# A change to a kernel

A Trainium2 kernel in Tile for eight cores. Each change is traced through the code before it is run; then its result is given, and at the end why.

## The inputs

From the reference program:

~~~python
D_MODEL = 1024
BATCH = 1
SEQ = 512
DEPTH = 2
GRID_W = 64
CTX_LEN = 256
N_MIXERS = 2
N_HEADS = 16
HEAD_DIM = D_MODEL // N_HEADS
NA_KH = 8
NA_KW = 16
SWA_KV_HEADS = 4
SWA_GROUP = N_HEADS // SWA_KV_HEADS
SWA_WINDOW = 128
SWA_BLOCK = 128
D_FF = 4 * D_MODEL
ROPE_BASE = 10000.0
NORM_EPS = 1e-6
NEG_INF = -1e30
N_NA_LAYERS = (DEPTH + 1) // 2
N_SWA_LAYERS = DEPTH // 2
kernel_name = "hybrid_natten_swa_prefix_dit"
_drawn_inputs = setup_float32
def setup_float32(seed: int = 0) -> dict:
    key = jax.random.key(0)
    ks = jax.random.split(key, 24)
    f = jnp.float32
    d = D_MODEL
    kv_w = SWA_KV_HEADS * HEAD_DIM
    def nrm(k, shape, scale):
        return jax.random.normal(k, shape, f) * scale
    return {
        "x": nrm(ks[0], (BATCH, SEQ, d), 1.0),
        "c": nrm(ks[1], (BATCH, d), 1.0),
        "ctx": nrm(ks[2], (BATCH, CTX_LEN, d), 1.0),
        "c_ctx": nrm(ks[3], (d,), 1.0),
        "ada_w": nrm(ks[4], (DEPTH, d, 6 * d), 0.5 * d ** -0.5),
        "ada_b": nrm(ks[5], (DEPTH, 6 * d), 0.02),
        "g_mix": 1.0 + nrm(ks[6], (DEPTH, d), 0.02),
        "g_mlp": 1.0 + nrm(ks[7], (DEPTH, d), 0.02),
        "mlp_w1": nrm(ks[8], (DEPTH, d, D_FF), d ** -0.5),
        "mlp_w2": nrm(ks[9], (DEPTH, D_FF, d), D_FF ** -0.5),
        "na_wqkv": nrm(ks[10], (N_NA_LAYERS, d, 3 * d), d ** -0.5),
        "na_q_gain": 1.0 + nrm(ks[11], (N_NA_LAYERS, HEAD_DIM), 0.02),
        "na_k_gain": 1.0 + nrm(ks[12], (N_NA_LAYERS, HEAD_DIM), 0.02),
        "na_rpb": nrm(ks[13], (N_NA_LAYERS, N_HEADS, 2 * NA_KH - 1, 2 * NA_KW - 1), 0.1),
        "na_wo": nrm(ks[14], (N_NA_LAYERS, d, d), d ** -0.5),
        "swa_wqkv": nrm(ks[15], (N_SWA_LAYERS, d, d + 2 * kv_w), d ** -0.5),
        "swa_q_gain": 1.0 + nrm(ks[16], (N_SWA_LAYERS, HEAD_DIM), 0.02),
        "swa_k_gain": 1.0 + nrm(ks[17], (N_SWA_LAYERS, HEAD_DIM), 0.02),
        "swa_sink": nrm(ks[18], (N_SWA_LAYERS, N_HEADS), 0.5),
        "swa_wo": nrm(ks[19], (N_SWA_LAYERS, d, d), d ** -0.5),
    }
def setup_float32(seed=0):
    import zlib
    import numpy as np
    out = dict(_drawn_inputs(seed))
    spreads = {}
    factors = {'g_mix': 8.0,
     'g_mlp': 4.422,
     'na_q_gain': 8.0,
     'na_k_gain': 8.0,
     'na_rpb': 8.0,
     'swa_q_gain': 8.0,
     'swa_k_gain': 8.0,
     'swa_sink': 8.0}
    for name, (base, spread) in spreads.items():
        noise = np.random.default_rng([zlib.crc32(name.encode()), seed]).standard_normal(out[name].shape)
        drawn = base * np.exp(spread * noise) if base else spread * noise
        out[name] = __import__('jax').numpy.asarray(drawn.astype(out[name].dtype))
    for name, factor in factors.items():
        out[name] = (out[name] * factor).astype(out[name].dtype)
    return out
def setup_inputs():
    return {k: jnp.asarray(v).astype(jnp.bfloat16) for k, v in setup_float32(0).items()}
~~~

## The kernel

This version passes the check below. Parts that the changes do not touch are left out, as marked.

~~~python
import numpy as np
import ml_dtypes
from concourse import mybir
import concourse.bass as bass
BF = mybir.dt.bfloat16
F32 = mybir.dt.float32
FR = mybir.dt.float32r
I32 = mybir.dt.int32
AF = mybir.ActivationFunctionType
ALU = mybir.AluOpType
AX = mybir.AxisListType
G8 = [list(range(8))]
ALL = ("core_a", "core_b", "hbm")
EPS = 1e-6
NEG = -1e30
MAGIC = 1597463007
def input_shard_spec():
    return {
        "c": (None, ALL),
        "c_ctx": (ALL,),
        "ada_w": (None, ALL, None),
        "na_rpb": (None, ALL, None, None),
        "na_wo": (None, None, ALL),
        "swa_wo": (None, None, ALL),
        "swa_sink": (None, ALL),
        "mlp_w1": (None, None, ALL),
        "mlp_w2": (None, ALL, None),
    }
# ... lines 29 to 56 left out
def kernel(tc, ins, outs):
    nc = tc.nc
    V, S, P, T = nc.vector, nc.scalar, nc.gpsimd, nc.tensor
# ... lines 60 to 65 left out
    with ExitStack() as es:
        ET = mybir.EngineType
# ... lines 68 to 73 left out
        def sb(shape, dt, name=None):
            cnt[0] += 1
            return pool.tile(shape, dt, name=name or f"t{cnt[0]}")
        def wk(shape, dt, tag, bufs=2):
            cnt[0] += 1
            return work.tile(shape, dt, name=f"w{cnt[0]}", tag=tag, bufs=bufs)
        def tg(shape, dt, tag):
            cnt[0] += 1
            return pool.tile(shape, dt, name=f"g{cnt[0]}", tag=tag)
        def ps(shape, dt=F32):
            cnt[0] += 1
            return psp.tile(shape, dt, name=f"p{cnt[0]}", tag="ps")
        def psS(dt=F32):
            cnt[0] += 1
            return pss.tile([128, 1024], dt, name=f"s{cnt[0]}", tag="S")
        def after(inst, dep):
            tc.add_manual_dep(inst.ins, dep.ins.name, mybir.DependencyInfo(
                mybir.DependencyClass.Sync, mybir.DependencyReason.DATA), reason="load order")
        def bcast(dst, src, pat, stream, kind="repeat"):
            with tc.collective(replica_groups=G8, shared_outs=[dst], sems=1, stream=stream) as cc:
                (recv,) = cc.sems
                inc = cc.remote_dma_broadcast_einops(dst, src, remote_sem=recv, **{kind: pat})
                return cc.wait_inc(recv, inc, acquire=[dst])
        AGP = "R p f -> S p R f"
        A2AP = "R p S f -> S p R f"
# ... lines 99 to 107 left out
        wq0 = sb([128, 8, 384], BF, "wq0")
# ... lines 109 to 122 left out
        def wq_load(m):
            return nc.sync.dma_start(out=wq0[:, :, m * 128:m * 128 + 128],
                                     in_=ins["na_wqkv"][0].rearrange("(k p) f -> p k f", p=128)[:, :, bass.ds(pid * 128 + m * 1024, 128)])
# ... lines 126 to 156 left out
        X = sb([128, 2, 272], BF, "X")
# ... lines 158 to 170 left out
        def chained(inst):
            after(inst, chain[0])
            chain[0] = inst
        chain[0] = p0g
        chained(nc.sync.dma_start(out=adaw0[:, 2048:4096], in_=ins["ada_w"][0, :, 2048:4096]))
        chained(nc.sync.dma_start(out=adaw0[:, 4096:6144], in_=ins["ada_w"][0, :, 4096:6144]))
        wo, w1, w2 = {}, {}, {}
        def load_layer(i):
            tiles = sb if i == 0 else None
            wo[i] = sb([128, 8, 128], BF)
            w1[i] = sb([128, 8, 512], BF) if i == 0 else tg([128, 8, 512], BF, "whi0")
            w2[i] = sb([128, 4, 1024], BF) if i == 0 else tg([128, 4, 1024], BF, "whi1")
            chained(nc.sync.dma_start(out=wo[i][:], in_=ins["na_wo" if i == 0 else "swa_wo"][0].rearrange("(k p) f -> p k f", p=128)))
            w1v = ins["mlp_w1"][i].rearrange("(k p) f -> p k f", p=128)
            w2v = ins["mlp_w2"][i].rearrange("(k p) f -> p k f", p=128)
            for q in range(2):
                chained(nc.sync.dma_start(out=w1[i][:, q * 4:q * 4 + 4, :], in_=w1v[:, q * 4:q * 4 + 4, :]))
            for q in range(2):
                chained(nc.sync.dma_start(out=w2[i][:, q * 2:q * 2 + 2, :], in_=w2v[:, q * 2:q * 2 + 2, :]))
        load_layer(0)
        uG = {"C": tg([128, 8, 256], BF, "ugC"), "L": tg([128, 8, 512], BF, "ugL")}
        ms0 = {"C": sb([128, 2], F32), "L": sb([128, 4], F32)}
        def x_in(c, key, t0, g, ev):
            pt = psS(BF)
            for e in range(2):
                for j in range(2):
                    T.transpose(pt[:, e * 256 + j * 128:e * 256 + j * 128 + 128], xt[c][:, j, (g * 2 + e) * 128:(g * 2 + e) * 128 + 128], idb)
            dst = uG[key][:, g * 2:g * 2 + 2, t0 * 128:t0 * 128 + 256]
            src = pt[:, 0:512].rearrange("p (e t) -> p e t", e=2)
            if ev is V:
                V.tensor_copy(dst, src)
            else:
                S.copy(dst, src)
        def x_sq(c, key, t0):
            for j in range(2):
                sq = wk([128, 1024], BF, "sq", 1)
                S.activation(sq[:], xt[c][:, j, :], AF.Square, accum_out=ms0[key][:, t0 + j:t0 + j + 1])
        SQ = {}
        def ssq_send(c):
            pq = ps([128, 2])
            for j in range(2):
                T.matmul(pq[:, j:j + 1], SQ[c][:, j * 128:j * 128 + 128], onesc[:], start=True, stop=True)
            own_ = sb([128, 2], F32)
            V.tensor_copy(own_[:], pq[:])
            allq = sb([128, 8, 2], F32)
            bcast(allq[:], own_[:], AGP, "q" + c)
            QQ[c] = allq
        def stats_a(ms, nt, v):
            epsms = sb([128, nt], F32)
            V.tensor_scalar(epsms[:], ms[:], EPS / 1024, EPS * EPS, ALU.mult, ALU.add)
            ln = sb([128, nt], F32)
            S.activation(ln[:], ms[:], AF.Ln, bias=epst[:], scale=1.0 / 1024)
            st2 = sb([128, nt, 2], BF)
            P.memset(st2[:], 0.0)
            S.activation(st2[:, :, v], ln[:], AF.Exp, scale=0.5)
            rstd = sb([128, nt], F32)
            S.activation(rstd[:], ln[:], AF.Exp, scale=-0.5)
            r2 = sb([128, nt], FR)
            S.activation(r2[:], ln[:], AF.Exp, scale=-1.0)
            return dict(nt=nt, rstd=rstd, r2=r2, epsms=epsms, st2=st2)
        def stats_b(st):
            nt = st["nt"]
            pr = psS()
            for j in range(nt):
                T.matmul(pr[0:2, j * 128:j * 128 + 128], st["st2"][:, j, :], idb, start=True, stop=True)
            rows = sb([2, nt * 128], BF)
            S.copy(rows[:], pr[0:2, 0:nt * 128])
            st["rows"] = rows
        def st_a(c):
            ms = sb([128, 2], F32)
            V.tensor_reduce(ms[:], QQ[c][:].rearrange("p r j -> p j r"), AX.X, ALU.add)
            ST[c] = stats_a(ms, 2, VV[c])
        def st_b(c):
            stats_b(ST[c])
        QQ, ST = {}, {}
        VV = {"C": 1, "A": 0, "B": 0}
        sx = {}
        for g in range(4):
            x_in("C", "C", 0, g, V)
        x_sq("C", "C", 0)
        vps = psS(BF)
        T.transpose(vps[:, 0:24], vecA[:], idb[0:24, 0:24])
        vA = sb([128, 24], F32, "vA")
        V.tensor_copy(vA[:], vps[:, 0:24])
        mod0 = sb([128, 2, 8, 2], F32, "mod0")
        V.tensor_reduce(mod0[:].rearrange("p j s v -> p (j s v)"), part0G[:].rearrange("p r f -> p f r"), AX.X, ALU.add)
        V.tensor_tensor(mod0[:], mod0[:], vA[:, 0:16].rearrange("p (j s) -> p j s", j=2).unsqueeze(3).to_broadcast([128, 2, 8, 2]), ALU.add)
        a0 = sb([128, 8, 2], F32, "a0")
        V.scalar_tensor_tensor(a0[:], mod0[:, 1], 1.0, vA[:, 16:24].unsqueeze(2).to_broadcast([128, 8, 2]), ALU.add, ALU.mult)
        sh0 = sb([128, 8, 2], BF, "sh0")
        V.tensor_copy(sh0[:], mod0[:, 0])
        def brow(shG, w, width):
            pb = psS()
            for k in range(8):
                T.matmul(pb[0:2, 0:width], shG[:, k, :], w[:, k, :], start=(k == 0), stop=(k == 7))
            r = sb([2, width], BF)
            S.copy(r[:], pb[0:2, 0:width])
            return r
        whi, wlo = {}, {}
        def fold(v):
            whi[v] = tg([128, 8, 384], BF, f"whi{v}")
            wlo[v] = tg([128, 8, 256], BF, f"wlo{v}")
            for k in range(8):
                if v == 1 and k % 2 == 0:
                    S.activation(whi[v][:, k, :], wq0[:, k, :], AF.Copy, scale=a0[:, k, v:v + 1])
                else:
                    V.tensor_scalar(whi[v][:, k, :], wq0[:, k, :], a0[:, k, v:v + 1], None, ALU.mult)
        def fold_lo(v):
            for k in range(8):
                V.scalar_tensor_tensor(wlo[v][:, k, :], wq0[:, k, 0:256], a0[:, k, v:v + 1], whi[v][:, k, 0:256], ALU.mult, ALU.subtract)
        fold(1)
        fold_lo(1)
        fold(0)
        own = {}
        def own_mods(layer, adaw, js, stream):
            nm = len(js)
            pmS = psS()
            pm = pmS[:, 0:32 * nm].rearrange("p (s m v) -> p s m v", s=8, m=nm)
            for s in range(8):
                for mi, j in enumerate(js):
                    c0 = j * 1024 + s * 128
                    T.matmul(pm[:, s, mi, :], adaw[:, c0:c0 + 128], s4[:], start=True, stop=True)
            part = sb([128, 8, nm * 2], F32)
            V.tensor_reduce(part[:].rearrange("p s (m v) -> p s m v", v=2), pm.rearrange("p s m (e v) -> p s m v e", e=2), AX.X, ALU.add)
            rec = sb([128, 8, nm * 2], F32)
            bcast(rec[:], part[:], A2AP, stream, kind="rearrange")
            return rec
        def own_mods2(layer, rec, js):
            vT = vBT[:]
            nm = len(js)
            md = sb([128, nm, 2], F32)
            V.tensor_reduce(md[:].rearrange("p m v -> p (m v)"), rec[:].rearrange("p r f -> p f r"), AX.X, ALU.add)
            V.tensor_tensor(md[:], md[:], vT[:, layer * 6 + js[0]:layer * 6 + js[-1] + 1].unsqueeze(2).to_broadcast([128, nm, 2]), ALU.add)
            for mi, j in enumerate(js):
                own[layer, j] = md[:, mi, :]
        def amul(layer, j, grow):
            a = sb([128, 2], F32)
            V.tensor_scalar(a[:], own[layer, j], 1.0, vBT[:, grow - 24:grow - 23], ALU.add, ALU.mult)
            return a
        def gather_sh(lst, stream):
            n = len(lst)
            s_ = sb([128, n, 2], F32)
            for i, (l, j) in enumerate(lst):
                V.tensor_copy(s_[:, i, :], own[l, j])
            g = sb([128, 8, n * 2], F32)
            bcast(g[:], s_[:].rearrange("p n v -> p (n v)"), AGP, stream)
            return g
        def gather_sh2(g, n):
            res = []
            for i in range(n):
                b = sb([128, 8, 2], BF)
                V.tensor_copy(b[:], g[:, :, i * 2:i * 2 + 2])
                res.append(b)
            return res
        gqk = sb([128, 1], F32, "gqk")
        vBT = sb([128, 18], F32, "vBT")
        def vec_t():
            vps = psS(BF)
            T.transpose(vps[:, 0:18], vec[:], idb[0:18, 0:18])
            V.tensor_copy(vBT[:], vps[:, 0:18])
            V.scalar_tensor_tensor(gqk[:], vBT[:, 16:17], 0.125, vBT[:, 17:18], ALU.mult, ALU.mult)
        qT = {"C": sb([128, 256], FR, "qTC"), "L": tg([128, 512], FR, "qTL")}
        kT = {"C": tg([128, 256], FR, "kTC"), "L": tg([128, 512], FR, "kTL")}
        Vt = {("C", j): sb([128, 128], BF) for j in range(2)}
        Vt.update({("L", j): sb([128, 128], BF) for j in range(4)})
        Vs = [sb([128, 128], BF) for _ in range(3)]
        def qkv0_hi(c, v, tiles, zs, ks):
            for k in ks:
                for z, j in zip(zs, tiles):
                    T.matmul(z[:], uG[c][:, k, j * 128:j * 128 + 128], whi[v][:, k, :], start=(k == 0), stop=False)
        def qkv0_lo(c, v, tiles, zs, ks):
            for k in ks:
                for z, j in zip(zs, tiles):
                    T.matmul(z[:, 0:256], uG[c][:, k, j * 128:j * 128 + 128], wlo[v][:, k, :], start=False, stop=False)
        def qkv0_b(c, zs, tiles):
            st = sx[c]
            for i, j in enumerate(tiles):
                T.matmul(zs[i][:], st["rows"][:, j * 128:j * 128 + 128], b0[:], start=False, stop=True)
        def qkv0_fin(c, zs, tiles):
            st = sx[c]
            nt = len(tiles)
            ss = wk([128, nt, 4], F32, f"ss{nt}")
            ln = wk([128, nt, 4], F32, f"ln{nt}")
            rq = wk([128, nt * 4], F32, f"rq{nt}")
            for i, j in enumerate(tiles):
                sq = wk([128, 256], F32, "qsq")
                S.activation(sq[:], zs[i][:, 0:256], AF.Square)
                V.tensor_reduce(ss[:, i, :], sq[:].rearrange("p (h d) -> p h d", h=4), AX.X, ALU.add)
            for i, j in enumerate(tiles):
                S.activation(ln[:, i, :], ss[:, i, :], AF.Ln, bias=st["epsms"][:, j:j + 1], scale=1.0 / 64)
            S.activation(rq[:], ln[:].rearrange("p a b -> p (a b)"), AF.Exp, scale=-0.5)
            for i, j in enumerate(tiles):
                S.activation(Vt[c, j][:], zs[i][:, 256:384], AF.Copy, scale=st["rstd"][:, j:j + 1])
            qns = []
            for i, j in enumerate(tiles):
                qn = wk([128, 256], FR, "qn", 4)
                qns.append(qn)
                V.tensor_tensor(qn[:].rearrange("p (h d) -> p h d", h=4), zs[i][:, 0:256].rearrange("p (h d) -> p h d", h=4),
                                rq[:, i * 4:i * 4 + 4].unsqueeze(2).to_broadcast([128, 4, 64]), ALU.mult)
            return qns
        def qkv0_tr(c, qns, tiles):
            for qn, j in zip(qns, tiles):
                pt = psS()
                T.matmul(pt[:, 0:128], qn[:, 0:128], idr[:], start=True, stop=True)
                T.matmul(pt[:, 128:256], qn[:, 128:256], idr[:], start=True, stop=True)
                tok = slice(j * 128, j * 128 + 128)
                S.activation(qT[c][:, tok], pt[:, 0:128], AF.Copy, scale=gqk[:])
                V.tensor_copy(kT[c][:, tok], pt[:, 128:256])
        ucnt = [0]
        class Unit:
            def __init__(self, smm, n, vts, po, hh, post):
                self.smm, self.n, self.vts, self.po, self.hh, self.post = smm, n, vts, po, hh, post
                self.i = ucnt[0]
                ucnt[0] += 1
            def s(self):
                self.sp = psS()
                self.smm(self.sp)
            def mx(self):
                self.nm = wk([128, 1], F32, "nm", 4)
                V.reduce_max(self.nm[:], self.sp[:, 0:self.n], AX.X, negate=True)
                self.pr = wk([128, 641], BF, "pr", 3)
                self.l = wk([128, 1], F32, "l", 4)
                S.activation(self.pr[:, 0:self.n], self.sp[:, 0:self.n], AF.Exp, bias=self.nm[:], accum_out=self.l[:])
            def norm(self):
                w = len(self.vts) * 128
                V.reciprocal(self.l[:], self.l[:])
                self.pn = wk([128, 640], BF, "pn", 3)
                V.tensor_scalar(self.pn[:, 0:w], self.pr[:, 0:w], self.l[:], None, ALU.mult)
            def tr(self):
                w = len(self.vts) * 128
                tp = ps([128, w], BF)
                for t in range(len(self.vts)):
                    T.transpose(tp[:, t * 128:t * 128 + 128], self.pn[:, t * 128:t * 128 + 128], idb)
                self.PT = wk([128, 640], BF, "PT", 3)
                if self.i % 2:
                    S.copy(self.PT[:, 0:w], tp[:])
                else:
                    V.tensor_copy(self.PT[:, 0:w], tp[:])
            def pv(self):
                hh = self.hh
                if hh == 0:
                    self.po.append(ps([128, 128]))
                po = self.po[0]
                for t, vt in enumerate(self.vts):
                    T.matmul(po[hh * 64:hh * 64 + 64, :], vt, self.PT[:, t * 128:t * 128 + 128], start=(t == 0), stop=(t == len(self.vts) - 1))
                if self.post:
                    self.post(po)
        def run_units(us, fills):
            n = len(us)
            us[0].s()
            for i in range(n + 2):
                if i + 1 < n:
                    us[i + 1].s()
                if i < n:
                    us[i].mx()
                if 0 <= i - 2 < n:
                    us[i - 2].pv()
                if 0 <= i - 1 < n:
                    us[i - 1].norm()
                    us[i - 1].tr()
                for f in fills.get(i, ()):
                    f()
        oT = {c: sb([128, 256], BF, "oT" + c) for c in "CAB"}
        oG = {}
        def ag_o(c):
            oG[c] = tg([128, 8, 256], BF, "re" + c)
            bcast(oG[c][:], oT[c][:], AGP, c)
        def ev_o(c, b, last):
            def f(po):
                V.tensor_copy(oT[c][:, b * 128:b * 128 + 128], po[:])
                if last:
                    ag_o(c)
            return f
        def units_ctx():
            us = []
            for b in range(2):
                po = []
                for hh in range(2):
                    hs = slice(hh * 64, hh * 64 + 64)
                    def smm(sp, hs=hs, b=b):
                        T.matmul(sp[:, 0:256], qT["C"][hs, b * 128:b * 128 + 128], kT["C"][hs, :], start=True, stop=True)
                    us.append(Unit(smm, 256, [Vt["C", j][:, hs] for j in range(2)], po, hh, ev_o("C", b, b == 1) if hh else None))
            return us
        def units_lat():
            us = []
            for b in range(4):
                w0 = (0, 64, 192, 256)[b]
                vl = ((Vt["L", 0], Vt["L", 1]), (Vs[0], Vs[1]), (Vs[1], Vs[2]), (Vt["L", 2], Vt["L", 3]))[b]
                po = []
                for hh in range(2):
                    hs = slice(hh * 64, hh * 64 + 64)
                    def smm(sp, hs=hs, b=b, hh=hh, w0=w0):
                        q = qT["L"][hs, b * 128:b * 128 + 128]
                        T.matmul(sp[:, 0:256], rev, Bt[:, hh, (0, 1, 1, 2)[b], :], start=True, stop=False)
                        T.matmul(sp[:, 0:256], q, kT["L"][hs, w0:w0 + 256], start=False, stop=True)
                        T.matmul(sp[:, 256:512], q, kT["C"][hs, :], start=True, stop=True)
                    us.append(Unit(smm, 512, [t[:, hs] for t in (*vl, Vt["C", 0], Vt["C", 1])], po, hh,
                                   ev_o("AB"[b // 2], b % 2, b % 2 == 1) if hh else None))
            return us
        zC = [ps([128, 384]) for _ in range(2)]
        qkv0_hi("C", 1, (0, 1), zC, range(8))
        for g in range(4):
            qkv0_lo("C", 1, (0, 1), zC, (2 * g, 2 * g + 1))
            x_in("A", "L", 0, g, S)
        sx["C"] = stats_a(ms0["C"], 2, 1)
        stats_b(sx["C"])
        b0 = brow(sh0, wq0, 384)
        fold_lo(0)
        zA = [ps([128, 384]) for _ in range(2)]
        for g in range(4):
            qkv0_hi("L", 0, (0, 1), zA, (2 * g, 2 * g + 1))
            if g == 0:
                qkv0_b("C", zC, (0, 1))
                x_sq("A", "L", 0)
            x_in("B", "L", 2, g, V)
        x_sq("B", "L", 2)
        qnC = qkv0_fin("C", zC, (0, 1))
        xTo = {"C": sb([128, 256], BF, "xTC"), "L": sb([128, 512], BF, "xTL")}
        P.dma_start(out=xTo["C"][:].unsqueeze(1), in_=uG["C"][:, bass.ds(ppid, 1), :])
        P.dma_start(out=xTo["L"][:].unsqueeze(1), in_=uG["L"][:, bass.ds(ppid, 1), :])
        qkv0_lo("L", 0, (0, 1), zA, range(8))
        sx["L"] = stats_a(ms0["L"], 4, 0)
        vec_t()
        qkv0_tr("C", qnC, (0, 1))
        stats_b(sx["L"])
        qkv0_b("L", zA, (0, 1))
        qnA = qkv0_fin("L", zA, (0, 1))
        zB = [ps([128, 384]) for _ in range(2)]
        HB = lambda ks: (lambda: qkv0_hi("L", 0, (2, 3), zB, ks))
        LB = lambda ks: (lambda: qkv0_lo("L", 0, (2, 3), zB, ks))
        QB = {}
        def fin_b():
            qkv0_b("L", zB, (2, 3))
            qkv0_tr("L", qnA, (0, 1))
            QB["q"] = qkv0_fin("L", zB, (2, 3))
        def mods_0():
            QB["rec"] = own_mods(0, adaw0, [2, 3, 4, 5], "m")
        Bt = sb([128, 2, 3, 256], BF, "Bt")
        for hh in range(2):
            for t, base in ((0, 16), (1, 8), (2, 0)):
                xv = bass.AP(X[:].tensor, X[:, hh, base:base + 1].offset, [list(X[:].ap[0]), [1, 32], [31, 8]])
                P.tensor_tensor(Bt[:, hh, t, :].rearrange("p (k r) -> p k r", r=8), xv,
                                big[:, 512 + t * 256:768 + t * 256].rearrange("p (k r) -> p k r", r=8), ALU.add)
        a_mlp0, g0, sh_m0 = [None], [None], [None]
        def mods0_a():
            own_mods2(0, QB["rec"], [2, 3, 4, 5])
            a_mlp0[0] = amul(0, 4, 38)
            g0[0] = gather_sh([(0, 3)], "m")
        def mods0_b():
            sh_m0[0] = gather_sh2(g0[0], 1)[0]
        run_units(units_ctx(), {
            0: [HB(range(0, 4))],
            1: [HB(range(4, 8)), LB(range(0, 2))],
            2: [LB(range(2, 8))],
            3: [fin_b, mods_0],
            5: [lambda: qkv0_tr("L", QB["q"], (2, 3))],
        })
        for i, s in enumerate((64, 192, 320)):
            a, b = s // 128, s // 128 + 1
            P.tensor_copy(Vs[i][0:64, :], Vt["L", a][64:128, :])
            P.tensor_copy(Vs[i][64:128, :], Vt["L", b][0:64, :])
        hin = {"C": xTo["C"][:], "A": xTo["L"][:, 0:256], "B": xTo["L"][:, 256:512]}
        H, HID, PART, REC, T2 = {}, {}, {}, {}, {}
        def send_u(c, hn, a, v, n=256):
            u = tg([128, n], BF, "us" + c)
            S.activation(u[:], hn, AF.Copy, scale=a[:, v:v + 1])
            g = tg([128, 8, n], BF, "ug" + c)
            bcast(g[:], u[:], AGP, c)
            uG[c] = g
            SQ[c] = wk([128, 256], BF, "sqs", 3)
            S.activation(SQ[c][:], hn, AF.Square)
        def wo_u(c, layer, a):
            v = VV[c]
            py = ps([128, 256])
            for r in range(8):
                T.matmul(py[:], wo[layer][:, r, :], oG[c][:, r, :], start=(r == 0), stop=(r == 7))
            hn = sb([128, 256], F32)
            V.scalar_tensor_tensor(hn[:], py[:], own[layer, 2][:, v:v + 1], hin[c], ALU.mult, ALU.add)
            H[c] = hn
            send_u(c, hn[:], a, v)
        PZ = {}
        def mlp1_k(c, layer, ms):
            for m in ms:
                pz = ps([128, 256])
                PZ[c, m] = pz
                ms_ = slice(m * 128, m * 128 + 128)
                for k in range(8):
                    T.matmul(pz[:], w1[layer][:, k, ms_], uG[c][:, k, :], start=(k == 0), stop=False)
        def mlp1_b(c, layer, brows, ms):
            if c not in HID or HID[c][1] != layer:
                HID[c] = (tg([128, 4, 256], BF, "hi" + c), layer)
            hid = HID[c][0]
            for m in ms:
                pz = PZ[c, m]
                T.matmul(pz[:], brows[:, m * 128:m * 128 + 128], ST[c]["rows"][:], start=False, stop=True)
                rl = wk([128, 256], F32, "rl", 3)
                S.activation(rl[:], pz[:], AF.Relu)
                V.tensor_tensor(hid[:, m, :], rl[:], rl[:], ALU.mult)
        def mlp1(c, layer, brows, ms):
            mlp1_k(c, layer, ms)
            mlp1_b(c, layer, brows, ms)
        def mlp2(c, layer, s2s):
            hid = HID[c][0]
            if 0 in s2s:
                PART[c] = tg([128, 8, 256], BF, "ug" + c)
            part = PART[c]
            for s2 in s2s:
                pz = ps([128, 512])
                for e in range(2):
                    s_ = s2 * 2 + e
                    for m in range(4):
                        T.matmul(pz[:, e * 256:e * 256 + 256], w2[layer][:, m, s_ * 128:s_ * 128 + 128], hid[:, m, :], start=(m == 0), stop=(m == 3))
                dst = part[:, s2 * 2:s2 * 2 + 2, :].rearrange("p s f -> p (s f)")
                if s2 % 2:
                    V.tensor_copy(dst, pz[:])
                else:
                    S.copy(dst, pz[:])
        def a2a(c, layer):
            rec = tg([128, 8, 256], BF, "re" + c)
            bcast(rec[:], PART[c][:], A2AP, c, kind="rearrange")
            REC[c] = rec
            pr2 = psS()
            for j in range(2):
                T.matmul(pr2[:, j * 128:j * 128 + 128], ST[c]["r2"][:, j:j + 1].to_broadcast([128, 128]), idr[:], start=True, stop=True)
            t2 = tg([128, 256], F32, "t2" + c)
            S.activation(t2[:], pr2[:, 0:256], AF.Copy, scale=own[layer, 5][:, VV[c]:VV[c] + 1])
            T2[c] = t2
        def red(c):
            py = ps([128, 256])
            for r in range(8):
                T.matmul(py[:], idb, REC[c][:, r, :], start=(r == 0), stop=(r == 7))
            tmp = wk([128, 256], F32, "rt", 3)
            V.tensor_tensor(tmp[:], py[:], T2[c][:], ALU.mult)
            return tmp
        bm = {}
        def bm0():
            bm[0] = brow(sh_m0[0], w1[0], 512)
        run_units(units_lat(), {
            1: [mods0_a],
            2: [mods0_b, lambda: wo_u("C", 0, a_mlp0[0])],
            3: [bm0],
            4: [lambda: ssq_send("C")],
            5: [lambda: mlp1_k("C", 0, (0,))],
            6: [lambda: mlp1_k("C", 0, (1,))],
            7: [lambda: st_a("C"), lambda: st_b("C"), lambda: mlp1_b("C", 0, bm[0], (0, 1))],
            8: [lambda: mlp1("C", 0, bm[0], (2,)), lambda: wo_u("A", 0, a_mlp0[0])],
            9: [lambda: mlp1("C", 0, bm[0], (3,)), lambda: ssq_send("A")],
        })
        a_mlp0 = a_mlp0[0]
        adaw1 = tg([128, 6144], BF, "adaw")
        wq1 = tg([128, 8, 256], BF, "wlo1")
        for q in range(3):
            chained(nc.sync.dma_start(out=adaw1[:, q * 2048:q * 2048 + 2048], in_=ins["ada_w"][1, :, q * 2048:q * 2048 + 2048]))
        wv = ins["swa_wqkv"][0].rearrange("(k p) f -> p k f", p=128)
        chained(nc.sync.dma_start(out=wq1[:, :, 0:128], in_=wv[:, :, bass.ds(pid * 128, 128)]))
        nc.sync.dma_start(out=wq1[:, :, 128:192], in_=wv[:, :, bass.ds((pid // 2) * 64 + 1024, 64)])
        nc.sync.dma_start(out=wq1[:, :, 192:256], in_=wv[:, :, bass.ds((pid // 2) * 64 + 1280, 64)])
        load_layer(1)
        mlp2("C", 0, (0, 1))
        st_a("A")
        mlp2("C", 0, (2, 3))
        a2a("C", 0)
        wo_u("B", 0, a_mlp0)
        st_b("A")
        mlp1("A", 0, bm[0], (0, 1))
        ssq_send("B")
        mlp1("A", 0, bm[0], (2, 3))
        gbq = sb([128, 2, 64], F32, "gbq")
        P.tensor_scalar(gbq[:, 0, :], gb[:, 0, :], 0.125, None, ALU.mult)
        P.tensor_copy(gbq[:, 1, :], gb[:, 1, :])
        rA = sb([128, 4, 3, 64], F32, "rA")
        rB = sb([128, 4, 3, 64], F32, "rB")
        gsw = gbq[:].rearrange("p g (a s f) -> p g a s f", a=2, s=2)
        for j in range(4):
            for h_ in range(3):
                P.tensor_tensor(rA[:, j, h_], gbq[:, h_ // 2], rope[:, 0, j], ALU.mult)
                for s_ in range(2):
                    P.tensor_tensor(rB[:, j, h_].rearrange("p (a s f) -> p a s f", a=2, s=2)[:, :, s_, :],
                                    gsw[:, h_ // 2, :, 1 - s_, :],
                                    rope[:, 1, j].rearrange("p (a s f) -> p a s f", a=2, s=2)[:, :, s_, :], ALU.mult)
        h1 = sb([128, 512], F32, "h1")
        h1v = h1[:].rearrange("p (r c) -> p r c", r=8)
        def h_next(c, ci):
            t_ = red(c)
            hn = wk([128, 256], F32, "hn1")
            V.tensor_tensor(hn[:], t_[:], H[c][:], ALU.add)
            send_u(c, hn[:], a_mix1, 0)
            P.tensor_copy(h1v[:, :, ci * 32:ci * 32 + 32], hn[:].rearrange("p (c r) -> p r c", r=8))
        mlp2("A", 0, (0, 1))
        st_a("B")
        tC = red("C")
        hC = sb([128, 256], F32, "hC1")
        V.tensor_tensor(hC[:], tC[:], H["C"][:], ALU.add)
        rec1 = own_mods(1, adaw1, [0, 1, 2, 3, 4, 5], "m")
        mlp2("A", 0, (2, 3))
        a2a("A", 0)
        st_b("B")
        mlp1("B", 0, bm[0], (0, 1))
        own_mods2(1, rec1, [0, 1, 2, 3, 4, 5])
        a_mix1 = amul(1, 1, 37)
        a_mlp1 = amul(1, 4, 39)
        g1 = gather_sh([(1, 0), (1, 3)], "m")
        send_u("C", hC[:], a_mix1, 1)
        mlp1("B", 0, bm[0], (2, 3))
        ssq_send("C")
        h_next("A", 0)
        sh_q1, sh_m1 = gather_sh2(g1, 2)
        b_q1 = brow(sh_q1, wq1, 256)
        mlp2("B", 0, (0, 1))
        st_a("C")
        ssq_send("A")
        mlp2("B", 0, (2, 3))
        a2a("B", 0)
        q1T = tg([128, 512], FR, "qTL")
        k1T = tg([128, 512], FR, "kTL")
        v1T = sb([64, 512], BF, "v1T")
        kcT = tg([128, 256], FR, "kTC")
        V1 = sb([128, 4, 64], BF, "V1")
        Vc = [sb([128, 64], BF) for _ in range(2)]
        ZC, FC = [], {}
        def qkv1c_mm():
            for j in range(2):
                z = ps([128, 128])
                ZC.append(z)
                tok = slice(j * 128, j * 128 + 128)
                for k in range(8):
                    T.matmul(z[:], uG["C"][:, k, tok], wq1[:, k, 128:256], start=(k == 0), stop=False)
                T.matmul(z[:], ST["C"]["rows"][:, tok], b_q1[:, 128:256], start=False, stop=True)
        def qkv1c_fin():
            stC = ST["C"]
            ssc = wk([128, 2], F32, "ssc")
            rq = wk([128, 2], F32, "rqc")
            for j in range(2):
                sq = wk([128, 64], F32, "csq")
                S.activation(sq[:], ZC[j][:, 0:64], AF.Square, accum_out=ssc[:, j:j + 1])
            for j in range(2):
                S.activation(ssc[:, j:j + 1], ssc[:, j:j + 1], AF.Ln, bias=stC["epsms"][:, j:j + 1], scale=1.0 / 64)
            S.activation(rq[:], ssc[:], AF.Exp, scale=-0.5)
            for j in range(2):
                S.activation(Vc[j][:], ZC[j][:, 64:128], AF.Copy, scale=stC["rstd"][:, j:j + 1])
            kns = []
            for j in range(2):
                kn = wk([128, 2, 64], FR, "kn")
                V.scalar_tensor_tensor(kn[:], ZC[j][:, 0:64].unsqueeze(1).to_broadcast([128, 2, 64]), rq[:, j:j + 1],
                                       gbq[:, 1, :].unsqueeze(1).to_broadcast([128, 2, 64]), ALU.mult, ALU.mult)
                kns.append(kn)
            FC["kn"] = kns
        def qkv1c_tr():
            pt = psS()
            for j in range(2):
                T.matmul(pt[:, j * 128:j * 128 + 128], FC["kn"][j][:].rearrange("p a d -> p (a d)"), idr[:], start=True, stop=True)
            V.tensor_copy(kcT[:], pt[:, 0:256])
        ZS, FQ = {}, {}
        def qkv1_mm(c):
            ZS[c] = []
            for j in range(2):
                z = ps([128, 256])
                ZS[c].append(z)
                tok = slice(j * 128, j * 128 + 128)
                for k in range(8):
                    T.matmul(z[:], uG[c][:, k, tok], wq1[:, k, :], start=(k == 0), stop=False)
        def qkv1_fin(c, ci):
            st, zs = ST[c], ZS[c]
            ss = wk([128, 2, 3], F32, "ss1")
            ln = wk([128, 2, 3], F32, "ln1")
            rq = wk([128, 6], F32, "rq1")
            vvs, qks = [], []
            for j in range(2):
                z = zs[j]
                T.matmul(z[:], st["rows"][:, j * 128:j * 128 + 128], b_q1[:], start=False, stop=True)
                sq = wk([128, 192], F32, "qsq1")
                S.activation(sq[:], z[:, 0:192], AF.Square)
                V.tensor_reduce(ss[:, j, :], sq[:].rearrange("p (h d) -> p h d", h=3), AX.X, ALU.add)
            for j in range(2):
                S.activation(ln[:, j, :], ss[:, j, :], AF.Ln, bias=st["epsms"][:, j:j + 1], scale=1.0 / 64)
            S.activation(rq[:], ln[:].rearrange("p a b -> p (a b)"), AF.Exp, scale=-0.5)
            for j in range(2):
                vv = wk([128, 64], BF, "vv", 4)
                S.activation(vv[:], zs[j][:, 192:256], AF.Copy, scale=st["rstd"][:, j:j + 1])
                vvs.append(vv)
            sw = lambda ap, s_: ap.rearrange("p h (a s f) -> p (h a) s f", a=2, s=2)[:, :, s_, :]
            qns, t1s, t2s = [], [], []
            for j in range(2):
                jj = ci * 2 + j
                qn = wk([128, 3, 64], F32, "qn1")
                V.tensor_tensor(qn[:], zs[j][:, 0:192].rearrange("p (h d) -> p h d", h=3),
                                rq[:, j * 3:j * 3 + 3].unsqueeze(2).to_broadcast([128, 3, 64]), ALU.mult)
                t2 = wk([128, 3, 64], F32, "rt2")
                for s_ in range(2):
                    P.tensor_tensor(sw(t2[:], s_), sw(qn[:], 1 - s_), sw(rB[:, jj], s_), ALU.mult)
                qns.append(qn)
                t2s.append(t2)
            for j in range(2):
                t1 = wk([128, 3, 64], F32, "rt1")
                V.tensor_tensor(t1[:], qns[j][:], rA[:, ci * 2 + j], ALU.mult)
                t1s.append(t1)
            for j in range(2):
                qk = wk([128, 4, 64], FR, "qk1")
                t1, t2 = t1s[j], t2s[j]
                V.tensor_tensor(qk[:, 0:2], t1[:, 0:2], t2[:, 0:2], ALU.add)
                V.tensor_tensor(qk[:, 2:4], t1[:, 2:3].to_broadcast([128, 2, 64]), t2[:, 2:3].to_broadcast([128, 2, 64]), ALU.add)
                qks.append(qk)
            FQ[c] = (qks, vvs)
        def qkv1_tr(c, ci):
            qks, vvs = FQ[c]
            pt = psS()
            pv_ = psS(BF)
            for j in range(2):
                qkf = qks[j][:].rearrange("p a d -> p (a d)")
                T.matmul(pt[:, j * 128:j * 128 + 128], qkf[:, 0:128], idr[:], start=True, stop=True)
                T.matmul(pt[:, 512 + j * 128:512 + j * 128 + 128], qkf[:, 128:256], idr[:], start=True, stop=True)
                T.transpose(pv_[0:64, j * 128:j * 128 + 128], vvs[j][:], idb)
            nat = lambda ap: ap.rearrange("p (r c) -> p r c", r=8)[:, :, ci * 32:ci * 32 + 32]
            src = lambda ap: ap.rearrange("p (c r) -> p r c", r=8)
            S.copy(nat(q1T[:]), src(pt[:, 0:256]))
            V.tensor_copy(nat(k1T[:]), src(pt[:, 512:768]))
            S.copy(nat(v1T[:]), src(pv_[0:64, 0:256]))
        st_b("C")
        qkv1c_mm()
        qkv1_mm("A")
        qkv1c_fin()
        h_next("B", 1)
        st_a("A")
        st_b("A")
        qkv1c_tr()
        qkv1_fin("A", 0)
        ssq_send("B")
        b_m1 = brow(sh_m1, w1[1], 512)
        qkv1_mm("B")
        qkv1_tr("A", 0)
        st_a("B")
        st_b("B")
        qkv1_fin("B", 1)
        qkv1_tr("B", 1)
        pt = ps([128, 4, 64], BF)
        for t in range(4):
            T.transpose(pt[:, t, :], v1T[:, t * 128:t * 128 + 128], idb[0:64, 0:64])
        V.tensor_copy(V1[:], pt[:])
        hin = {"A": h1[:, 0:256], "B": h1[:, 256:512]}
        oT = {"A": sb([128, 256], BF, "o1A"), "B": sb([128, 256], BF, "o1B")}
        def units1(js):
            us = []
            for j in js:
                lo, hi = max(0, j - 1), min(3, j + 1)
                w = (hi - lo + 1) * 128
                po = []
                for hh in range(2):
                    hs = slice(hh * 64, hh * 64 + 64)
                    def smm(sp, hs=hs, j=j, hh=hh, lo=lo, hi=hi, w=w):
                        q = q1T[hs, j * 128:j * 128 + 128]
                        T.matmul(sp[:, 0:w], q, k1T[hs, lo * 128:hi * 128 + 128], start=True, stop=False)
                        if j > 0:
                            T.matmul(sp[:, 0:128], idb, mlo, start=False, stop=(j == 3))
                        if j < 3:
                            T.matmul(sp[:, w - 128:w], idb, mup, start=False, stop=True)
                        if w == 384:
                            T.matmul(sp[:, 384:512], q, kcT[hs, 0:128], start=True, stop=True)
                            T.matmul(sp[:, 512:640], q, kcT[hs, 128:256], start=True, stop=True)
                        else:
                            T.matmul(sp[:, w:w + 256], q, kcT[hs, :], start=True, stop=True)
                        T.matmul(sp[:, w + 256:w + 257], onesr[:], sinkr[:, hh:hh + 1], start=True, stop=True)
                    vts = [V1[:, t, :] for t in range(lo, hi + 1)] + [Vc[0][:], Vc[1][:]]
                    us.append(Unit(smm, w + 257, vts, po, hh, ev_o("AB"[j // 2], j % 2, j % 2 == 1) if hh else None))
            return us
        run_units(units1((0, 1, 2, 3)), {
            7: [lambda: wo_u("A", 1, a_mlp1)],
            9: [lambda: ssq_send("A")],
        })
        mlp1_k("A", 1, (0, 1))
        st_a("A")
        st_b("A")
        mlp1_b("A", 1, b_m1, (0, 1))
        wo_u("B", 1, a_mlp1)
        mlp1("A", 1, b_m1, (2, 3))
        ssq_send("B")
        mlp2("A", 1, (0, 1))
        st_a("B")
        mlp2("A", 1, (2, 3))
        a2a("A", 1)
        st_b("B")
        mlp1("B", 1, b_m1, (0, 1))
        mlp1("B", 1, b_m1, (2, 3))
        def final(c, ci):
            t_ = red(c)
            hf = sb([128, 256], BF)
            V.tensor_tensor(hf[:], t_[:], H[c][:], ALU.add)
            pt = ps([128, 256], BF)
            for j in range(2):
                T.transpose(pt[:, j * 128:j * 128 + 128], hf[:, j * 128:j * 128 + 128], idb)
            fin = sb([128, 2, 128], BF)
            V.tensor_copy(fin[:].rearrange("p j f -> p (j f)"), pt[:])
            fg = tg([128, 2, 8, 128], BF, ("wlo0", "ugC")[ci])
            bcast(fg[:], fin[:], "R p j f -> S p j R f", c)
            nc.sync.dma_start(out=out[0, ci * 256:ci * 256 + 256, :].rearrange("(j p) f -> p j f", p=128),
                              in_=fg[:].rearrange("p j r f -> p j (r f)"))
# ... lines 866 to 871 left out
~~~

## The check

Each version is built for the chip and then run in the instruction-level simulator with its race detector on. The run must end, and the outputs must be finite and agree with the reference within bounds. A version can fail by a data race, a semaphore race, a deadlock, NaN or inf, wrong values, a read of memory that it has not written, or a refusal by the build. The simulator fills memory that was never written with NaN and refuses most reads of bytes that still belong to an earlier tile. Tile gives a tile its slot at its first write; tiles of one tag take their slots in the order in which the code first writes them, while other ready work may be reordered; a deadlock over slots is found when the kernel is built. The race detector takes semaphore waits and drains, with what follows from them, as order. Queue order serves between TensorE's matmuls and transposes, except in the row-tile case below; on another engine it does not order a compute instruction's write after an earlier compute instruction's read, whatever the distance. It also counts as data races, when nothing orders them, two engines on one PSUM bank and 32-partition quadrant, reads included; two matmuls from different row tiles of one tiling mode into one bank and quadrant; and two Pool instructions in which different Q7 cores both read or both write the same 16 partitions, the cores being counted from each operand's start partition. A wait on an engine's compute instruction covers its earlier compute instructions. Most reads of SBUF or PSUM bytes last written under another tensor's name are refused, padding included.

## Change 1, to the kernel above

~~~diff
--- before.py
+++ after.py
@@ -210,11 +210,13 @@
             pq = ps([128, 2])
             for j in range(2):
                 T.matmul(pq[:, j:j + 1], SQ[c][:, j * 128:j * 128 + 128], onesc[:], start=True, stop=True)
-            own_ = sb([128, 2], F32)
-            V.tensor_copy(own_[:], pq[:])
-            allq = sb([128, 8, 2], F32)
-            bcast(allq[:], own_[:], AGP, "q" + c)
-            QQ[c] = allq
+            def post():
+                own_ = sb([128, 2], F32)
+                V.tensor_copy(own_[:], pq[:])
+                allq = sb([128, 8, 2], F32)
+                bcast(allq[:], own_[:], AGP, "q" + c)
+                QQ[c] = allq
+            return post
         def stats_a(ms, nt, v):
             epsms = sb([128, nt], F32)
             V.tensor_scalar(epsms[:], ms[:], EPS / 1024, EPS * EPS, ALU.mult, ALU.add)
@@ -234,14 +236,14 @@
             for j in range(nt):
                 T.matmul(pr[0:2, j * 128:j * 128 + 128], st["st2"][:, j, :], idb, start=True, stop=True)
             rows = sb([2, nt * 128], BF)
-            S.copy(rows[:], pr[0:2, 0:nt * 128])
             st["rows"] = rows
+            return lambda: S.copy(rows[:], pr[0:2, 0:nt * 128])
         def st_a(c):
             ms = sb([128, 2], F32)
             V.tensor_reduce(ms[:], QQ[c][:].rearrange("p r j -> p j r"), AX.X, ALU.add)
             ST[c] = stats_a(ms, 2, VV[c])
         def st_b(c):
-            stats_b(ST[c])
+            return stats_b(ST[c])
         QQ, ST = {}, {}
         VV = {"C": 1, "A": 0, "B": 0}
         sx = {}
@@ -264,8 +266,11 @@
             for k in range(8):
                 T.matmul(pb[0:2, 0:width], shG[:, k, :], w[:, k, :], start=(k == 0), stop=(k == 7))
             r = sb([2, width], BF)
-            S.copy(r[:], pb[0:2, 0:width])
-            return r
+            return r, lambda: S.copy(r[:], pb[0:2, 0:width])
+        def do(f):
+            p = f()
+            if p:
+                p()
         whi, wlo = {}, {}
         def fold(v):
             whi[v] = tg([128, 8, 384], BF, f"whi{v}")
@@ -413,11 +418,10 @@
                 po = self.po[0]
                 for t, vt in enumerate(self.vts):
                     T.matmul(po[hh * 64:hh * 64 + 64, :], vt, self.PT[:, t * 128:t * 128 + 128], start=(t == 0), stop=(t == len(self.vts) - 1))
-                if self.post:
-                    self.post(po)
         def run_units(us, fills):
             n = len(us)
             us[0].s()
+            later = []
             for i in range(n + 2):
                 if i + 1 < n:
                     us[i + 1].s()
@@ -428,8 +432,13 @@
                 if 0 <= i - 1 < n:
                     us[i - 1].norm()
                     us[i - 1].tr()
-                for f in fills.get(i, ()):
-                    f()
+                if 0 <= i - 2 < n and us[i - 2].post:
+                    us[i - 2].post(us[i - 2].po[0])
+                for p in later:
+                    p()
+                later = [p for p in [f() for f in fills.get(i, ())] if p]
+            for p in later:
+                p()
         oT = {c: sb([128, 256], BF, "oT" + c) for c in "CAB"}
         oG = {}
         def ag_o(c):
@@ -473,8 +482,9 @@
             qkv0_lo("C", 1, (0, 1), zC, (2 * g, 2 * g + 1))
             x_in("A", "L", 0, g, S)
         sx["C"] = stats_a(ms0["C"], 2, 1)
-        stats_b(sx["C"])
-        b0 = brow(sh0, wq0, 384)
+        do(lambda: stats_b(sx["C"]))
+        b0, cp = brow(sh0, wq0, 384)
+        cp()
         fold_lo(0)
         zA = [ps([128, 384]) for _ in range(2)]
         for g in range(4):
@@ -492,7 +502,7 @@
         sx["L"] = stats_a(ms0["L"], 4, 0)
         vec_t()
         qkv0_tr("C", qnC, (0, 1))
-        stats_b(sx["L"])
+        do(lambda: stats_b(sx["L"]))
         qkv0_b("L", zA, (0, 1))
         qnA = qkv0_fin("L", zA, (0, 1))
         zB = [ps([128, 384]) for _ in range(2)]
@@ -544,10 +554,12 @@
             py = ps([128, 256])
             for r in range(8):
                 T.matmul(py[:], wo[layer][:, r, :], oG[c][:, r, :], start=(r == 0), stop=(r == 7))
-            hn = sb([128, 256], F32)
-            V.scalar_tensor_tensor(hn[:], py[:], own[layer, 2][:, v:v + 1], hin[c], ALU.mult, ALU.add)
-            H[c] = hn
-            send_u(c, hn[:], a, v)
+            def post():
+                hn = sb([128, 256], F32)
+                V.scalar_tensor_tensor(hn[:], py[:], own[layer, 2][:, v:v + 1], hin[c], ALU.mult, ALU.add)
+                H[c] = hn
+                send_u(c, hn[:], a, v)
+            return post
         PZ = {}
         def mlp1_k(c, layer, ms):
             for m in ms:
@@ -561,14 +573,16 @@
                 HID[c] = (tg([128, 4, 256], BF, "hi" + c), layer)
             hid = HID[c][0]
             for m in ms:
-                pz = PZ[c, m]
-                T.matmul(pz[:], brows[:, m * 128:m * 128 + 128], ST[c]["rows"][:], start=False, stop=True)
-                rl = wk([128, 256], F32, "rl", 3)
-                S.activation(rl[:], pz[:], AF.Relu)
-                V.tensor_tensor(hid[:, m, :], rl[:], rl[:], ALU.mult)
+                T.matmul(PZ[c, m][:], brows[:, m * 128:m * 128 + 128], ST[c]["rows"][:], start=False, stop=True)
+            def post():
+                for m in ms:
+                    rl = wk([128, 256], F32, "rl", 3)
+                    S.activation(rl[:], PZ[c, m][:], AF.Relu)
+                    V.tensor_tensor(hid[:, m, :], rl[:], rl[:], ALU.mult)
+            return post
         def mlp1(c, layer, brows, ms):
             mlp1_k(c, layer, ms)
-            mlp1_b(c, layer, brows, ms)
+            return mlp1_b(c, layer, brows, ms)
         def mlp2(c, layer, s2s):
             hid = HID[c][0]
             if 0 in s2s:
@@ -604,17 +618,18 @@
             return tmp
         bm = {}
         def bm0():
-            bm[0] = brow(sh_m0[0], w1[0], 512)
+            bm[0], cp = brow(sh_m0[0], w1[0], 512)
+            return cp
         run_units(units_lat(), {
             1: [mods0_a],
             2: [mods0_b, lambda: wo_u("C", 0, a_mlp0[0])],
             3: [bm0],
             4: [lambda: ssq_send("C")],
             5: [lambda: mlp1_k("C", 0, (0,))],
-            6: [lambda: mlp1_k("C", 0, (1,))],
-            7: [lambda: st_a("C"), lambda: st_b("C"), lambda: mlp1_b("C", 0, bm[0], (0, 1))],
-            8: [lambda: mlp1("C", 0, bm[0], (2,)), lambda: wo_u("A", 0, a_mlp0[0])],
-            9: [lambda: mlp1("C", 0, bm[0], (3,)), lambda: ssq_send("A")],
+            6: [lambda: st_a("C"), lambda: mlp1_k("C", 0, (1,))],
+            7: [lambda: st_b("C")],
+            8: [lambda: mlp1_b("C", 0, bm[0], (0, 1)), lambda: mlp1("C", 0, bm[0], (2,))],
+            9: [lambda: mlp1("C", 0, bm[0], (3,)), lambda: wo_u("A", 0, a_mlp0[0])],
         })
         a_mlp0 = a_mlp0[0]
         adaw1 = tg([128, 6144], BF, "adaw")
@@ -627,14 +642,15 @@
         nc.sync.dma_start(out=wq1[:, :, 192:256], in_=wv[:, :, bass.ds((pid // 2) * 64 + 1280, 64)])
         load_layer(1)
         mlp2("C", 0, (0, 1))
-        st_a("A")
+        do(lambda: ssq_send("A"))
         mlp2("C", 0, (2, 3))
         a2a("C", 0)
-        wo_u("B", 0, a_mlp0)
-        st_b("A")
-        mlp1("A", 0, bm[0], (0, 1))
-        ssq_send("B")
-        mlp1("A", 0, bm[0], (2, 3))
+        do(lambda: wo_u("B", 0, a_mlp0))
+        st_a("A")
+        do(lambda: st_b("A"))
+        do(lambda: mlp1("A", 0, bm[0], (0, 1)))
+        do(lambda: ssq_send("B"))
+        do(lambda: mlp1("A", 0, bm[0], (2, 3)))
         gbq = sb([128, 2, 64], F32, "gbq")
         P.tensor_scalar(gbq[:, 0, :], gb[:, 0, :], 0.125, None, ALU.mult)
         P.tensor_copy(gbq[:, 1, :], gb[:, 1, :])
@@ -664,21 +680,22 @@
         rec1 = own_mods(1, adaw1, [0, 1, 2, 3, 4, 5], "m")
         mlp2("A", 0, (2, 3))
         a2a("A", 0)
-        st_b("B")
-        mlp1("B", 0, bm[0], (0, 1))
+        do(lambda: st_b("B"))
+        do(lambda: mlp1("B", 0, bm[0], (0, 1)))
         own_mods2(1, rec1, [0, 1, 2, 3, 4, 5])
         a_mix1 = amul(1, 1, 37)
         a_mlp1 = amul(1, 4, 39)
         g1 = gather_sh([(1, 0), (1, 3)], "m")
         send_u("C", hC[:], a_mix1, 1)
-        mlp1("B", 0, bm[0], (2, 3))
-        ssq_send("C")
+        do(lambda: mlp1("B", 0, bm[0], (2, 3)))
+        do(lambda: ssq_send("C"))
         h_next("A", 0)
         sh_q1, sh_m1 = gather_sh2(g1, 2)
-        b_q1 = brow(sh_q1, wq1, 256)
+        b_q1, cp = brow(sh_q1, wq1, 256)
+        cp()
         mlp2("B", 0, (0, 1))
         st_a("C")
-        ssq_send("A")
+        do(lambda: ssq_send("A"))
         mlp2("B", 0, (2, 3))
         a2a("B", 0)
         q1T = tg([128, 512], FR, "qTL")
@@ -785,21 +802,22 @@
             S.copy(nat(q1T[:]), src(pt[:, 0:256]))
             V.tensor_copy(nat(k1T[:]), src(pt[:, 512:768]))
             S.copy(nat(v1T[:]), src(pv_[0:64, 0:256]))
-        st_b("C")
+        do(lambda: st_b("C"))
         qkv1c_mm()
         qkv1_mm("A")
         qkv1c_fin()
         h_next("B", 1)
         st_a("A")
-        st_b("A")
+        do(lambda: st_b("A"))
         qkv1c_tr()
         qkv1_fin("A", 0)
-        ssq_send("B")
-        b_m1 = brow(sh_m1, w1[1], 512)
+        do(lambda: ssq_send("B"))
+        b_m1, cp = brow(sh_m1, w1[1], 512)
+        cp()
         qkv1_mm("B")
         qkv1_tr("A", 0)
         st_a("B")
-        st_b("B")
+        do(lambda: st_b("B"))
         qkv1_fin("B", 1)
         qkv1_tr("B", 1)
         pt = ps([128, 4, 64], BF)
@@ -838,18 +856,18 @@
         })
         mlp1_k("A", 1, (0, 1))
         st_a("A")
-        st_b("A")
-        mlp1_b("A", 1, b_m1, (0, 1))
-        wo_u("B", 1, a_mlp1)
-        mlp1("A", 1, b_m1, (2, 3))
-        ssq_send("B")
+        do(lambda: st_b("A"))
+        do(lambda: mlp1_b("A", 1, b_m1, (0, 1)))
+        do(lambda: wo_u("B", 1, a_mlp1))
+        do(lambda: mlp1("A", 1, b_m1, (2, 3)))
+        do(lambda: ssq_send("B"))
         mlp2("A", 1, (0, 1))
         st_a("B")
         mlp2("A", 1, (2, 3))
         a2a("A", 1)
-        st_b("B")
-        mlp1("B", 1, b_m1, (0, 1))
-        mlp1("B", 1, b_m1, (2, 3))
+        do(lambda: st_b("B"))
+        do(lambda: mlp1("B", 1, b_m1, (0, 1)))
+        do(lambda: mlp1("B", 1, b_m1, (2, 3)))
         def final(c, ci):
             t_ = red(c)
             hf = sb([128, 256], BF)
~~~

### Trace

1. Hunks in the diff's order.
 - `ssq_send`: the matmuls into `pq` (tag "ps") stay; the copy to `own_`, the broadcast on stream "q"+c and `QQ[c]` move into a returned `post`.
 - `stats_b`, `st_b`: the copy PSUM to `rows` (source `pr`, tag "S") becomes a returned lambda.
 - `brow`: returns `(r, copy)`; `do` is added, which runs f and then its post.
 - `Unit.pv`: no longer calls `self.post`. `run_units` calls it after `norm` and `tr` of the next unit, then runs `later`, then the fills.
 - Top-level calls of `stats_b` and `brow` are adapted.
 - `wo_u`: `hn`, `H[c]` and `send_u` move into a post. `mlp1_b`: Relu and square move into a post; `mlp1` returns it.
 - `bm0` returns the copy. The fills of `units_lat` are shifted; `ssq_send("A")` and `st_a("A")` move after the units.
 - The remaining straight-line calls are wrapped in `do`.

2. Are all callers adapted? `brow` has four: `b0, cp`, `bm[0], cp`, `b_q1, cp`, `b_m1, cp`; each unpacks two values, and each copy is run or returned. `stats_b` has `sx["C"]`, `sx["L"]` (both in `do`) and `st_b`. Every straight-line `st_b`, `wo_u`, `ssq_send`, `mlp1` and `mlp1_b` in the printed text is inside `do`, and the rest are fills. Lines 866 to 871 are left out and come after `final`; nothing printed says that they call a changed function. A dropped post is not found.

3. Do the fills return only callables or None? `HB`, `LB`, `fin_b`, `mods_0`, `qkv0_tr`, `mods0_a`, `mods0_b`, `st_a` and `mlp1_k` have no return value, so `if p` drops them. `wo_u`, `ssq_send`, `bm0`, `st_b`, `mlp1` and `mlp1_b` return functions. The last list is run by `for p in later: p()` after the loop.

4. How many PSUM slots exist? From the printed code: `zC` (2) and `zA` (2) are live together, since `qkv0_hi("L", 0, (0, 1), zA, ...)` at g == 0 precedes `qkv0_b("C", zC, ...)`; so "ps" has at least 4 banks. `qkv1_tr` writes `pt` and `pv_` interleaved, so "S" has at least 2 slots of [128,1024] F32, 2 banks each. The Trainium skill's PSUM page gives 8 banks of 2 KiB per partition; 4 + 2*2 = 8, hence exactly 4 "ps" and 2 "S".

5. `units_ctx`, n = 4, trips 0 to 5. `zB` holds two "ps" slots from fill 0 until `fin_b` at fill 3.
 - i=2: `us[0].pv` takes `po` b0, `us[1].tr` takes `tp`: four live.
 - i=3: `us[1].pv` finishes `po` b0; `us[2].tr` needs a slot. Formerly `po` had its reader before this `tr`; now the reader comes after it. Can `tp` starve? The previous `tp` is freed by the copy to `PT` of unit 1, which depends only on its transposes. Live: zB0, zB1, po, tp = 4. It fits. Then `ev_o` frees `po`, and `fin_b` frees `zB`.
 - i=5: `us[3].post` runs `ag_o("C")`, so `oG["C"]` is set before `units_lat`.

6. `units_lat`, n = 8, trips 0 to 9; data order of the deferred pieces.
 - Fill 2: `mods0_b`, then the matmuls of `wo_u("C")` on `oG["C"]`. Its post runs at i=3 and sets `H`, `uG["C"]`, `SQ["C"]`.
 - Fill 3: `bm0` uses `sh_m0[0]` (fill 2); copy at i=4.
 - Fill 4: `ssq_send("C")` reads `SQ["C"]`, set at i=3; post at i=5 sets `QQ["C"]`.
 - Fill 5: `mlp1_k("C", 0, (0,))` reads `uG["C"]`. Fill 6: `st_a("C")` reads `QQ["C"]`. Fill 7: `st_b`, copy to `rows` at i=8 in `later`.
 - Fill 8: `mlp1_b` reads `ST[c]["rows"]`. Would this be before the copy is traced? `for p in later` stands above the line that calls the fills, so the write precedes the read and Tile sees the dependence. `bm[0]` was copied at i=4.
 - Fill 9: `mlp1 (3,)` and `wo_u("A")`; `oG["A"]` came from unit 3's post at i=5. Their posts run after the loop, setting `SQ["A"]` and `hid[:, 3]`.

7. "ps" slots in the same loop, worst trips.
 - i=2/3: `po` b0, `py`, `tp`: three. i=4/5: `po` b1, `pq`, `tp`: three. Fill 5 adds PZ0, after `po` b1 and `pq` got their readers.
 - i=6: PZ0, `po` b2, `tp` of unit 5, then PZ1: four.
 - i=7: PZ0, PZ1, `po` b2, `tp` of unit 6: four; the unit 5 `tp` is freed by its `PT` copy. `ev_o` then frees `po` b2.
 - i=8: `po` b3 and `tp` of unit 7 beside PZ0 and PZ1: four. Fill 8 wants PZ2 while the Relu of PZ0 and PZ1 is deferred to i=9. Is there a cycle? PZ2 waits only for `tp`, whose reader is `S.copy(self.PT[:, 0:w], tp[:])` for unit 7 (odd), traced earlier in the same trip and waiting only on its transposes. PZ2 gets that slot.
 - i=9: `us[7].pv` reuses `po` b3 and allocates nothing; no `tr` runs as i-1 = 8. `ev_o`, then the three Relu reads, free all four; PZ3 and `py` follow. The count reaches 4 and never 5.

8. "S" slots. Fill 3 writes `pb` in a slot freed by `mx(3)`. At i=4 `us[5].s()` is traced before both `mx(4)` and the deferred copy. It needs one of sp4 or pb freed: `mx(4)` reads sp4 on VectorE and ScalarE, needing nothing from sp5. Through `mx(4)` no wait comes back to sp5. Fill 7's `pr` meets no further `s()`, as sp7 was the last at i=6, and its copy at i=8 frees it.

9. Could a core stall waiting for a peer that waits for it? PZ0's bias matmul at fill 8 needs `rows`, hence the "qC" receive. Each core sends "qC" in the post at i=5, whose data come from `SQ["C"]` through `pq`, ahead of that matmul. The printed code is the same on every core, so each stream's broadcasts come in one order everywhere. `ssq_send("A")` moves behind `mlp2("C", 0, (0, 1))`, alone on "qA"; its receiver `st_a("A")` moves behind `do(lambda: wo_u("B", 0, a_mlp0))`. The next "qA" send still follows a2a of A, which needs every core's `ST["A"]`. Two rounds cannot overlap.

10. Late-bound names. `wo_u`'s post reads `hin[c]`, rebound only before `units1`; the layer-0 posts have run by then. `a` is a parameter, evaluated at fill 9 as `a_mlp0[0]`, before `a_mlp0 = a_mlp0[0]`. `mlp1_b`'s post takes its own `ms`, `hid` and `PZ[c, m]`; C's keys 0 to 3 are distinct and not overwritten. The post's `rl` rotation of 3 is still written and read pairwise.

11. `units1`: fill 7 does `wo_u("A", 1)`, with `oG["A"]` from i=5; post at i=8. Fill 9 reads the new `SQ["A"]`, and its post runs after the loop, before `st_a("A")`. At i=8 the "ps" slots hold `py`, `po` j=3 and `tp`: three. The wider sp (641 columns) is in "S" and unchanged.

12. Bank rules. The skill's PSUM page says two engines must not be in one bank and quadrant at once. Each tile keeps whole banks, and each deferred reader depends on the tile's last matmul, so the reads remain ordered. The two halves of `po` are different quadrants, and `first_mm` clears only the quadrants written; `post` reads after both. PZ0 stays an open group longer, alone in its bank. Operands of all moved instructions are unchanged, so their legality stands.

13. Weighing: the riskiest place is trip 8, where PZ0, PZ1 and `po` b3 are held and PZ2 takes the fourth bank; `S.copy(self.PT[:, 0:w], tp[:])` closes it. The next is `rows`, closed by `later` running before the fills. No fault remains on the printed lines, so a pass is the expected result, with a residual risk from scheduling of slots.

Verdict before the run: it passes the check (chance of passing: 90 in 100).

### Result

The version passed the check.

## Why change 1 passed

A near version read memory that it had not written, or went out of bounds:

~~~text
concourse.bass_interp.WorkerFailure: Worker process crashed during simulation: 1 (exit code 1), 2 (exit code 1), 3 (exit code 1), 4 (exit code 1), 5 (exit code 1), 6 (exit code 1), 7 (exit code 1), 8 (exit code 1)
Worker 1 raised RuntimeError: Attempt to read data for sbuf tensor t244_1016 (id: 183) accessed memory that's uninitialized
(The other workers' errors are in this exception's `raised`, and on stderr.)
~~~

From that version to this one:

~~~diff
--- before.py
+++ after.py
@@ -435,8 +435,7 @@
                 if 0 <= i - 2 < n and us[i - 2].post:
                     us[i - 2].post(us[i - 2].po[0])
-                nxt = [f() for f in fills.get(i, ())]
                 for p in later:
                     p()
-                later = [p for p in nxt if p]
+                later = [p for p in [f() for f in fills.get(i, ())] if p]
             for p in later:
                 p()
~~~

The riskiest hand-over is `rows`. `stats_b` sets `st["rows"] = rows` at once but returns the copy that writes it, `lambda: S.copy(rows[:], pr[0:2, 0:nt * 128])`. In `run_units(units_lat(), ...)`, fill 7 returns that lambda and fill 8 calls `mlp1_b`, whose matmul reads `ST[c]["rows"][:]`. Tile draws dependences from code order, so the copy must be traced first. It is: `for p in later: p()` stands above `later = [p for p in [f() for f in fills.get(i, ())] if p]`, so in trip 8 the copy precedes the matmul.

The near version called the fills first, through `nxt`, so fill 8 traced its matmuls before fill 7's copy. Its message reports an uninitialized read of SBUF tensor `t244_1016`. An unnamed `sb` tile is called `t{cnt}`, and `rows` is such a tile. The message does not name the pair, but code order singles it out: no other fill reads what the preceding fill's post writes. Fill 4 needs fill 2's post and fill 6 needs fill 4's, each two trips back, and fill 9 of `units1` follows fill 7's post at trip 8.

Slots hold too: at trip 8 PZ0, PZ1, `po` and `tp` fill the four "ps" slots, and the `PT` copy frees `tp` for PZ2 without waiting for the deferred Relu.

On a chip. No chip run of this version is shown, and a pass in the simulator leaves that open.

The trace in hindsight. The forecast was right. Step 6 decided it: it asked whether `mlp1_b` is traced before the copy to `rows` and closed that on `for p in later` standing above the fills; the near version, with those two swapped, failed on an uninitialized read. One remark in step 1 is false: only `ssq_send("A")` moves after the units; `st_a("A")` already stood after them and only moves further down, as step 9 has it. Recounted: four `brow` callers; "ps" peaks at four in trips 6, 7, 8 and 9 of `units_lat`, as it does in trips 2 and 3 of `units_ctx`. Step 4's four "ps" and two "S" slots were derived from what is live together plus the eight banks, as the pool lines are left out. The clean build and run settle the doubt about slots in steps 5, 7 and 8, and step 2's reservation about the left-out lines after `final`.

To carry over. When PSUM copies are returned as closures and run a trip later, check for each pair of consecutive fills that the deferred write is traced before the next fill that reads its tile: here the order of `later` and the fills inside one trip decides it.
